# A change to a kernel

A Trainium2 kernel in raw Bass. Each change is traced through the code before it is run; then its result is given, and at the end why.

## The inputs

From the reference program:

~~~python
D_MODEL = 1024
BATCH = 1
SEQ = 512
DEPTH = 2
N_MIXERS = 2
CONV_CHANNELS = D_MODEL
CONV_WIDTH = 31
HEAD_DIM = 64
HEADS_PER_GROUP = 4
DILATION_PAIRS = ((128, 1), (512, 4), (2048, 16))
N_GROUPS = len(DILATION_PAIRS)
N_HEADS = N_GROUPS * HEADS_PER_GROUP
D_ATTN = N_HEADS * HEAD_DIM
N_BUCKETS = 32
REL_MAX_DISTANCE = 2048
D_FF = -(-8 * D_MODEL // (3 * 256)) * 256
EPS = 1e-6
N_CONV_LAYERS = (DEPTH + 1) // 2
N_ATTN_LAYERS = DEPTH // 2
NEG_INF = -1e30
DEPTH_2 = 1
RET_HEADS = 8
DSA_HEADS = 8
RET_WIDTH = RET_HEADS * HEAD_DIM
DSA_WIDTH = DSA_HEADS * HEAD_DIM
MIX_WIDTH = RET_WIDTH + DSA_WIDTH
IDX_HEADS = 8
IDX_DIM = 64
TOPK_MAX = 256
RET_CHUNK = 128
Q_BLOCK = 128
D_FF_2 = 2816
CONV_WIDTH_2 = 3
ROPE_THETA = 10000.0
IN_SIZES = (RET_WIDTH, RET_WIDTH, RET_WIDTH, RET_WIDTH,
            DSA_WIDTH, HEAD_DIM, HEAD_DIM,
            IDX_HEADS * IDX_DIM, IDX_DIM, IDX_HEADS)
_drawn_inputs = setup_inputs
def setup_inputs(seed=0):
    out = dict(first_inputs(seed))
    for name, value in second_inputs(seed + 1).items():
        if name != "x":
            out[name + "_2"] = value
    return out
def setup_inputs(seed=0):
    import zlib
    import numpy as np
    out = dict(_drawn_inputs(seed))
    spreads = {}
    factors = {'conv_b_pw1': 2.685,
     'conv_ln_b': 3.103,
     'mix_norm_post_2': 3.507,
     'ffn_norm_pre_2': 3.483,
     'ffn_norm_post_2': 5.084,
     'conv_b_2': 7.058}
    for name, (base, spread) in spreads.items():
        noise = np.random.default_rng([zlib.crc32(name.encode()), seed]).standard_normal(out[name].shape)
        drawn = base * np.exp(spread * noise) if base else spread * noise
        out[name] = __import__('jax').numpy.asarray(drawn.astype(out[name].dtype))
    for name, factor in factors.items():
        out[name] = (out[name] * factor).astype(out[name].dtype)
    return out
~~~

## The kernel

This version passes the check below. Parts that the changes do not touch are left out, as marked.

~~~python
import concourse.bass as bass
from concourse import mybir
from concourse.alu_op_type import AluOpType as ALU
from contextlib import ExitStack
F32 = mybir.dt.float32
F32R = mybir.dt.float32r
ACT = mybir.ActivationFunctionType
AX = mybir.AxisListType
P = 128
SEQ = 512
D_MODEL = 1024
DT = D_MODEL // P
# ... lines 13 to 87 left out
INP_KINDS = ["kv", "iq", "iq", "aq", "aq", "rk", "rq", "rv", "rk", "rq", "rv", "rg", "rg"]
INP_BANKS = [(2, 3), (0, 1), (6, 7)] + [(0, 1)] * 9 + [(0, 3)]
# ... lines 90 to 103 left out
class Layer:
    def __init__(self, name, n, kt, base):
        self.name, self.n, self.kt, self.base = name, n, kt, base
# ... lines 107 to 109 left out
    def v(self, mult=1, add=0):
# ... lines 111 to 134 left out
def build(nc, a, out):
    layers, base = {}, 0
    for name, n, kt in LAYERS:
        layers[name] = Layer(name, n, kt, base)
        base += n
    units = base
    order = [layers[x[0]] for x in LAYERS]
    kts = [l.kt for l in order for _ in range(l.n)]
# ... lines 143 to 147 left out
    with ctx:
# ... lines 149 to 166 left out
        cmat = sb("cmat", [P, 9, P])
# ... lines 168 to 250 left out
        PS = [ctx.enter_context(nc.psum_tensor(f"PS{i}", [P, SEQ], F32)) for i in range(8)]
        AUX = PS[4:8]
# ... lines 253 to 257 left out
        ident, ones, swap, dup, dupswap, headsum = (cmat[:, i, :] for i in range(6))
        sel = [cmat[0:GROUP_HEADS, 6 + i, :] for i in range(2)]
        later = cmat[:, 8, :]
# ... lines 261 to 287 left out
        const2_in = sem("const2_in")
# ... lines 289 to 297 left out
        acc_free = sem("acc_free")
        x_ready = sem("x_ready")
# ... lines 300 to 368 left out
        f_applied = sem("f_applied")
# ... lines 370 to 436 left out
        def _(sp):
            def load(L, src, j):
                u = j.plus(L.base)
# ... lines 440 to 495 left out
                        if j - 4 in ROPE_UNITS:
                            swap_halves(j - 4)
                        if j == 10:
                            decay(0)
                            decay(1)
                        load(L, a["inp"], At(j))
                    swap_halves(9)
                    continue
                if L.name == "wout":
                    for j in range(L.n):
                        if j == 1:
                            decay(2)
                            decay(3)
                        load(L, a["wout"], At(j))
                    continue
                steps(sp, L.n, lambda j: load(L, a[L.name], j))
            for m in (0, 2, 6, 4):
                if m >= DT - POOL_LAST:
                    sp.wait_ge(x_pool, m - DT + POOL_LAST + 1)
                else:
                    sp.wait_ge(x_ready, 48 + m + 1)
                sp.dma_start(out[:, m, :], X[:, m, :]).then_inc(out_done[0], 16)
            for i in range(2):
                sp.wait_ge(out_done[i], 16 * (DT // 2))
        @block.tensor
        def _(pe):
            def after(made, base):
                return lambda k: (made, base + k + 1)
            def product(b, kt, half, k, x_hi, x_lo, bank=None, first=0, last=None):
                dst = PS[2 * b + half if bank is None else bank]
                last = kt - 1 if last is None else last
                c = k * COLS + half * P
                wh, wl = W_hi[b][:, c:c + P], W_lo[b][:, c:c + P]
                nc.tensor.matmul(dst[:], wh, x_hi[:, k, :], start=(k == first), stop=False)
                nc.tensor.matmul(dst[:], wh, x_lo[:, k, :], start=False, stop=False)
                return nc.tensor.matmul(dst[:], wl, x_hi[:, k, :], start=False, stop=(k == last))
            def products(b, kt, half, x_hi, x_lo, between=None):
                for k in range(kt):
                    last = product(b, kt, half, k, x_hi, x_lo)
                    if between is not None and k % 2 and k < kt - 1:
                        between()
                last.then_inc(acc_ready, 1)
                if between is not None:
                    between()
            def both_halves(b, kt, x_hi, x_lo, ready):
                for k in range(kt):
                    pe.wait_ge(*ready(k))
                    for half in range(2):
                        last = product(b, kt, half, k, x_hi, x_lo)
                        if k == kt - 1:
                            last.then_inc(acc_ready, 1)
            def unit(L, j, x_hi, x_lo, ready=None, between=None, beside_second=None):
                u = j.plus(L.base)
                pe.wait_ge(w_lo, u.v(1, 1))
                if u.i is not None or u.c >= 2:
                    pe.wait_ge(acc_free, u.v(1, -1))
                if ready is not None:
                    both_halves(u.parity, L.kt, x_hi, x_lo, ready)
                    return
                products(u.parity, L.kt, 0, x_hi, x_lo, between)
                products(u.parity, L.kt, 1, x_hi, x_lo, between or beside_second)
            def rms_sum(n):
                if n:
                    pe.wait_ge(std_made, n)
                pe.wait_ge(ss_made, SS_BASE[n] + SS_ADDS[n])
                nc.tensor.matmul(AUX[0][:], ones, SSUM[:], start=True, stop=True).then_inc(stat_ready, 1)
            def token_sum(n):
                pe.wait_ge(std_made, n)
                for part in range(3):
                    if part == 0:
                        pe.wait_ge(ss_made, SS_BASE[n] + SS_ADDS[n])
                    else:
                        pe.wait_ge(sq_made, 8 * n + 6 + part)
                    src = (SSUM, SQ[:, 0, :], SQ[:, 1, :])[part]
                    for b in range(4):
                        last = nc.tensor.matmul(AUX[0][:, b:b + 1], tokens(src, b), ones[:, 0:1],
                                                start=(part == 0 and b == 0), stop=(part == 2 and b == 3))
                last.then_inc(stat_ready, 1)
            def first_sum():
                pe.wait_ge(ss_made, SS_ADDS[MIX0])
# ... lines 576 to 581 stand in the diff
                last.then_inc(made, 1)
            def linear(name, x_hi=H_hi, x_lo=H_lo, ready=None, norm=None, beside_last=None):
                L = layers[name]
                def step(j):
                    first = j.i is None and j.c == 0
                    last = j.i is None and j.c == L.n - 1
                    unit(L, j, x_hi, x_lo, ready if first else None, None, beside_last if last else None)
                    if first and norm is not None:
                        rms_sum(norm)
                steps(pe, L.n, step, first=1)
            pe.wait_ge(const_in, 16)
            def bias_products():
                pe.wait_ge(tab_in, 32)
                pe.wait_ge(pads_set, 2)
                pe.wait_ge(const2_in, 16)
                pe.wait_ge(acc_free, layers["pw2"].base)
                for g in range(3):
                    nc.tensor.matmul(PS[1 + g][0:GROUP_HEADS, 0:DIAG], table[:, GROUP_HEADS * g:GROUP_HEADS * (g + 1)],
                                     onehot[:, g, :], start=True, stop=True).then_inc(fvec_ps, 1)
            def conv_tap(n):
                m, t = PE_TAPS[n]
                p = [x for x, _ in PE_TILES].index(m)
                c, x = n // CHUNK, n % CHUNK
                if n == 0:
                    pe.wait_ge(std_made, 1)
                if n in (0, *PE_ENDS):
                    pe.wait_ge(u_lo, p + 1)
                    pe.wait_ge(r_copied, COPIED_NORMS.index(MIX0) + 1)
                    if p == 2:
                        pe.wait_ge(conv_pe_taken, 1)
                if x == 0:
                    pe.wait_ge(diag_made, c + 1)
                d_hi, d_lo = D_hi[c % 3][:, x, :], D_lo[c % 3][:, x, :]
                x_hi, x_lo = UP_hi[:, p % 2, t:t + SEQ], UP_lo[:, p % 2, t:t + SEQ]
                nc.tensor.matmul(AUX[p % 2][:], d_hi, x_hi, start=n in (0, *PE_ENDS), stop=False)
                nc.tensor.matmul(AUX[p % 2][:], d_hi, x_lo, start=False, stop=False)
                nc.tensor.matmul(AUX[p % 2][:], d_lo, x_hi, start=False, stop=t == CONV_WIDTH - 1).then_inc(conv_pe, 1)
            L = layers["pw1"]
            for k in range(L.kt):
                if k == 0:
                    pe.wait_ge(first_lo, 1)
                if k == DT // 2:
                    pe.wait_ge(w_lo, 1)
                pe.wait_ge(h_lo_made, k + 1)
                for half in range(2):
                    last = product(0, L.kt, half, k, H_hi, H_lo)
                    if k == L.kt - 1:
                        last.then_inc(acc_ready, 1)
            for j in range(1, L.n):
                pe.wait_ge(w_lo, j + 1)
                if j >= 2:
                    pe.wait_ge(acc_free, j - 1)
                for half in range(2):
                    for k in range(L.kt):
                        last = product(j % 2, L.kt, half, k, H_hi, H_lo)
                        if k == L.kt - 1:
                            last.then_inc(acc_ready, 1)
                        g = SLOTS * j + 8 * half + k
                        if g == SUM0_AT:
                            first_sum()
                        if g == SPREAD0_AT:
                            pe.wait_ge(r_made, MIX0 + 1)
                            token_spread(AUX[1], r_ps)
                        if g >= FIRST_TAP and g % 2 == 0:
                            conv_tap((g - FIRST_TAP) // 2)
            for n in range(TAPS_INSIDE, len(PE_TAPS)):
                conv_tap(n)
                if n == 55:
                    bias_products()
            pe.wait_ge(acc_free, L.n)
            pe.wait_ge(ln_sum, len(MEAN_POOL) - 1)
            nc.tensor.matmul(PS[0][:], ones, SSUM[:], start=True, stop=False)
            pe.wait_ge(conv_made, MADE.index(5) + 1)
            nc.tensor.matmul(PS[0][:], ones, CV[:, 5, :], start=False, stop=False)
            pe.wait_ge(conv_made, MADE.index(6) + 1)
            nc.tensor.matmul(PS[0][:], ones, CV[:, 6, :], start=False, stop=False)
            pe.wait_ge(conv_made, MADE.index(7) + 1)
            nc.tensor.matmul(PS[0][:], ones, CV[:, 7, :], start=False, stop=True).then_inc(ln_sum_ready, 1)
            pe.wait_ge(fvec_made, 3)
            for n, m in enumerate(LN_SUMS):
                if m == LN_PAIR:
                    pe.wait_ge(xc_made, DT + 1)
# ... lines 664 to 669 stand in the diff
                pe.wait_ge(acc_free, L.base)
                for k in range(L.kt + 1):
                    if k < L.kt:
                        pe.wait_ge(h_lo_made, H_BASE[FFN_PRE] + k + 1)
                        for half in range(2):
                            last = product(L.base % 2, L.kt, half, k, H_hi, H_lo)
                            if k == L.kt - 1:
                                last.then_inc(acc_ready, 1)
                    if k:
                        last = product(1 - L.base % 2, L.kt, 0, k - 1, H_hi, H_lo)
                        if k == L.kt:
                            last.then_inc(acc_ready, 1)
                for k in range(L.kt):
                    last = product(1 - L.base % 2, L.kt, 1, k, H_hi, H_lo)
                    if k == L.kt - 1:
                        last.then_inc(acc_ready, 1)
                    if k == 3:
                        pe.wait_ge(ss_made, SS_BASE[FFN_PRE] + SS_ADDS[FFN_PRE])
                        pe.wait_ge(std_made, FFN_PRE)
                        for b in range(4):
                            tok = nc.tensor.matmul(AUX[0][:, b:b + 1], tokens(SSUM, b), ones[:, 0:1], start=(b == 0), stop=(b == 3))
                        tok.then_inc(stat_ready, 1)
                pe.wait_ge(w_lo, L.base + 3)
                for half in range(2):
                    for k in range(L.kt):
                        last = product(L.base % 2, L.kt, half, k, H_hi, H_lo, 6 + half)
                        if k == L.kt - 1:
                            last.then_inc(acc_ready, 1)
                        if half == 0 and k == 2:
                            pe.wait_ge(r_made, FFN_PRE + 1)
                            token_spread(AUX[1], r_ps)
            def feed_forward(l, norm):
                if norm == FFN_PRE:
                    L = layers[f"gu{l}a"]
                    three_units(L)
                    steps(pe, L.n, lambda j: None if j.i is None and j.c < 3 else unit(L, j, H_hi, H_lo), first=3)
                else:
                    linear(f"gu{l}a", ready=after(h_lo_made, H_BASE[norm]), norm=norm)
                linear(f"dn{l}a", HID_hi, HID_lo, ready=after(hid_lo_made, gu_base[f"gu{l}a"]))
                linear(f"gu{l}b")
                linear(f"dn{l}b", HID_hi, HID_lo, ready=after(hid_lo_made, gu_base[f"gu{l}b"]))
            feed_forward(0, FFN0)
            L = layers["qkv"]
            S_BANK, T_BANK, PV_BANK, ROW_BANK = PS[2:4], PS[4:6], PS[6], PS[7]
            def evicted(kind, t):
                return 2 * QKV_UNITS.index((kind, t // 2)) + t % 2 + 1
            def value_transposes(t):
                pe.wait_ge(qkv_made, evicted("v", t))
                if t in (2, 4):
                    pe.wait_ge(row_made, t // 2)
                elif t:
                    pe.wait_ge(v_tok, t)
                for b in range(4):
                    last = nc.tensor.transpose(ROW_BANK[:, b * P:(b + 1) * P], tokens(VQK[:, t, :], b), ident)
                last.then_inc(v_t, 1)
            def dilated_scores(n):
                t, blks = JOBS[n]
                pe.wait_ge(qkv_made, evicted("k", t | 1))
                if n:
                    pe.wait_ge(l_made, 2 * n)
                for blk, c, w, keys in blks:
                    for i in range(2):
                        lo = HD * i
                        k = VQK[lo:lo + HD, 12 + t, :]
                        k = k[:, P * keys[0]:P * (keys[-1] + 1)] if t < 2 else tokens(k, blk)
                        last = nc.tensor.matmul(S_BANK[i][:, c:c + w], tokens(VQK[lo:lo + HD, 6 + t, :], blk), k,
                                                start=True, stop=True)
                        if blk == blks[-1][0]:
                            last.then_inc(s_made, 1)
            def chunks(n):
                return [(blk, c + P * i, key) for blk, c, w, keys in JOBS[n][1] for i, key in enumerate(keys)]
            def dilated_transposes(n):
                if n == 0:
                    pe.wait_ge(std_made, MIX1 + 1)
                for i in range(2):
                    pe.wait_ge(e_made, 2 * n + i + 1)
                    if n:
                        pe.wait_ge(pt_made, 2 * n + i - 1)
                    for x, (blk, c, key) in enumerate(chunks(n)):
                        last = nc.tensor.transpose(T_BANK[i][:, x * P:(x + 1) * P], LE[:, 2 * (n % 2) + i, c:c + P], ident)
# ... lines 750 to 773 left out
            def spread(t):
# ... lines 775 to 779 left out
                for b in range(4):
                    for i in range(2):
                        h = 4 * b + 2 * (t % 2) + i
                        last = nc.tensor.matmul(T_BANK[t % 2][HD * i:HD * (i + 1), b * P:(b + 1) * P],
                                                RW[:, t // 2, h:h + 1].to_broadcast([P, HD]), ident, start=True, stop=True)
# ... lines 785 to 800 left out
            for j in range(1, L.n):
                u = L.base + j
                pe.wait_ge(w_lo, u + 1)
                if j == 1:
                    pe.wait_ge(acc_free, u - 1)
# ... lines 806 to 814 left out
            pe.wait_ge(w_lo, L.base + 1)
            pe.wait_ge(l_made, 16)
            for k in range(L.kt):
# ... lines 818 to 825 left out
                for half in range(2):
                    last = product(L.base % 2, L.kt, half, k, HID_hi, HID_lo)
# ... lines 828 to 833 left out
            def kv_transposes():
                pe.wait_ge(std_made, FINAL + 1)
                for i in range(2):
                    pe.wait_ge(inp_taken, i + 1)
                    for b in range(4):
                        last = nc.tensor.transpose(AUX[i][:, b * P:(b + 1) * P], A2[i][:, b * P:(b + 1) * P], ident)
                    last.then_inc(kv_tr, 1)
            def index_scores(p):
# ... lines 842 to 848 left out
                for i in range(2):
                    lo, w = HD * i, P * (b + 1)
                    nc.tensor.matmul(AUX[(2 * p + i) % 4][:, 0:w], IQ[lo:lo + HD, t, b * P:(b + 1) * P],
# ... lines 852 to 854 left out
                w = P * (b + 1)
                if n == 0:
                    pe.wait_ge(idx_rel, 24)
                else:
                    pe.wait_ge(a_e, 2 * n)
                if b == 0:
                    pe.wait_ge(rope_made, 5 + t)
                for i in range(2):
                    nc.tensor.matmul(S_BANK[i][:, 0:w], AQ[HD * i:HD * (i + 1), t, b * P:(b + 1) * P],
                                     KK[HD * i:HD * (i + 1), 0:w], start=True, stop=True).then_inc(a_s, 1)
            def dsa_transposes(n, i):
                b, t = DSA_JOBS[n]
                pe.wait_ge(a_p, 2 * n + i + 1)
                if i:
                    pe.wait_ge(a_pt, 2 * n + 1)
                elif n:
                    pe.wait_ge(oa_made, n)
                for c in range(b + 1):
                    last = nc.tensor.transpose(TO_BANK[:, c * P:(c + 1) * P], E2[:, i, c * P:(c + 1) * P], ident)
                last.then_inc(a_pt_ps, 1)
            def dsa_values(n):
                b, t = DSA_JOBS[n]
                pe.wait_ge(a_pt, 2 * n + 2)
                for c in range(b + 1):
                    for i in range(2):
                        last = nc.tensor.matmul(TO_BANK[HD * i:HD * (i + 1), 0:P], AV[:, c, :],
                                                PT2[:, i, c * P:(c + 1) * P], start=(c == 0), stop=(c == b))
                last.then_inc(a_o, 1)
            def rv_transposes(n):
                pe.wait_ge(inp_taken, 2 * (7 if n < 2 else 10) + n % 2 + 1)
                if n >= 2:
                    pe.wait_ge(rd_made, 16)
                src = T4[(2 if n < 2 else 0) + n % 2]
                for b in range(4):
                    last = nc.tensor.transpose(RS_BANK[n % 2][:, b * P:(b + 1) * P], src[:, b * P:(b + 1) * P], ident)
                last.then_inc(rv_ps, 1)
            def ret_scores(n):
                t, mb = RET_JOBS[n]
                if n % 4 == 0:
                    pe.wait_ge(rv_tok, 2 if t < 2 else 4)
                    pe.wait_ge(rope_made, (11, 12, 15, 16)[t])
                if n:
                    pe.wait_ge(rd_made, 2 * n)
                for i in range(2):
                    lo = HD * i
                    nc.tensor.matmul(RS_BANK[i][:, 0:SEQ - P * mb], RQK[lo:lo + HD, 4 + t, P * mb:P * (mb + 1)],
                                     RQK[lo:lo + HD, t, P * mb:SEQ], start=True, stop=True).then_inc(rs_ps, 1)
            def ret_values(n):
                t, mb = RET_JOBS[n]
                pe.wait_ge(rd_made, 2 * n + 2)
                if mb == 0 and t:
                    pe.wait_ge(rstd, t)
                for i in range(2):
                    lo, c = HD * i, HD * (2 * t + i)
                    last = nc.tensor.matmul(RO_BANK[lo:lo + HD, P * mb:SEQ], RVT[:, mb, c:c + HD],
                                            A2[i][:, 0:SEQ - P * mb], start=(mb == 0), stop=(mb == 3))
                last.then_inc(ro_ps, 1)
            def head_sum(t):
                pe.wait_ge(r_sq, t + 1)
                pe.wait_ge(r_out, t + 1)
                nc.tensor.matmul(RO_BANK[:], headsum, SSUM[:], start=True, stop=True).then_inc(rsum_ps, 1)
            def beside(g):
                if g == STAT_AT:
                    pe.wait_ge(ssum2, 8)
                    nc.tensor.matmul(AUX[1][:], ones, SSUM2[:], start=True, stop=True).then_inc(stat2_ready, 1)
                    rms_sum(FINAL)
                if g == KV_AT:
                    kv_transposes()
                if g in INDEX_AT:
                    index_scores(INDEX_AT.index(g))
                if g in RV_AT:
                    rv_transposes(RV_AT.index(g))
                if g in HEADSUM_AT:
                    head_sum(HEADSUM_AT.index(g))
                if g in RET_LAST_AT:
                    ret_values(4 * RET_LAST_AT.index(g) + 3)
                if g in RET_AT:
                    n = RET_AT.index(g)
                    if n % 4:
                        ret_values(n - 1)
# ... lines 935 to 940 stand in the diff
                if r == 2 and 1 <= q <= 16:
                    dsa_transposes(q - 1, 1)
                if r == 4 and 1 <= q <= 16:
                    dsa_values(q - 1)
            unit(L, At(0), H_hi, H_lo, after(h_lo_made, H_BASE[FINAL]))
            for j in range(1, L.n):
                u = L.base + j
                pe.wait_ge(w_lo, u + 1)
                if j == 1:
                    pe.wait_ge(acc_free, u - 1)
                for half in range(2):
                    if j == 3:
                        pe.wait_ge(inp_taken, 2 + half + 1)
                    if j >= 4:
                        pe.wait_ge(inp_taken, 2 * (j - 1) + half + 1)
                    if (j, half) == (12, 1):
                        pe.wait_ge(a_e, 32)
                    for k in range(L.kt):
                        last = product(u % 2, L.kt, half, k, H_hi, H_lo, INP_BANKS[j][half])
                        if k == L.kt - 1:
                            last.then_inc(acc_ready, 1)
                        beside(SLOTS * j + 8 * half + k)
            L = layers["wout"]
            pe.wait_ge(w_lo, L.base + 1)
            pe.wait_ge(inp_taken, 25)
            for k in (4, 5, 6, 7, 0, 1, 2, 3):
                if k < 4:
                    pe.wait_ge(m_lo_made, k + 1)
                else:
                    pe.wait_ge(a_lo_made, k - 3)
                for half in range(2):
                    last = product(L.base % 2, L.kt, half, k, H_hi, H_lo, first=4, last=3)
# ... lines 973 to 981 stand in the diff
            token_spread(AUX[1], r_ps)
            token_spread(AUX[2], r_ps)
        def split_hi(act, L, j):
            u = j.plus(L.base + 2)
            if u.i is None and u.c >= units:
                return
            kt = L.kt if u.i is not None else kts[u.c]
            hi_of(act, u, kt)
        def hi_of(act, u, kt):
            b = u.parity
            n = kt * COLS
            act.wait_ge(raw_in[b], u.half(16, 16))
            if u.i is not None or u.c >= 2:
                act.wait_ge(acc_ready, u.v(2, -2))
            nc.scalar.activation(W_hi[b][:, 0:n], W_raw[b][:, 0:n], ACT.Copy).then_inc(w_hi, 1)
        @block.scalar
        def _(act):
            act.dma_start(cmat[:, 0:2, :], a["cmat"][:, 0:2, :]).then_inc(const_in, 16)
            act.wait_ge(gain_in, 16)
            act.wait_ge(eps_set, 2)
            warms = [0]
            def warm_table(function):
                if warms[0]:
                    act.wait_ge(warmed, warms[0])
                nc.scalar.activation(warm[:, 0:1], epst[:], function).then_inc(warmed, 1)
                warms[0] += 1
            def h_hi(n, gain, m):
                if n:
                    act.wait_ge(x_ready, m.v(1, X_BASE[n] + 1))
                if n == FFN0 and m.i is None and m.c == 0:
                    act.wait_ge(rows_out, 16)
                dst = H_hi[:, bass.ds(m.v(), 1), :].rearrange("p o n -> p (o n)")
                src = X[:, bass.ds(m.v(), 1), :].rearrange("p o n -> p (o n)")
                scale = vec(gain, m) if gain is not None else FG[:, bass.ds(m.v(), 1)]
                nc.scalar.activation(dst, src, ACT.Copy, scale=scale).then_inc(h_hi_made, 1)
            def square(n, m, src=None):
                if src is None:
                    src = X[:, bass.ds(m.v(), 1), :].rearrange("p o n -> p (o n)")
                first = m.i is None and m.c == 0
                i = m.v(1, SS_BASE[n] - 2) if m.i is not None or m.c >= 2 else SS_BASE[n]
                if i if isinstance(i, int) else True:
                    act.wait_ge(ss_made, i)
                if first and n:
                    act.wait_ge(stat_ready, n)
                if first and n == FFN0:
                    act.wait_ge(ln_sum_ready, 1)
                dst = SSUM[:] if first else SQ[:, m.parity, :]
                nc.scalar.activation(dst, src, ACT.Square).then_inc(sq_made, 1)
                if n == FINAL:
                    dst = SSUM2[:] if first else SQ2[:, m.parity, :]
                    if m.i is not None or m.c >= 3:
                        act.wait_ge(ssum2, m.v(1, -2))
                    nc.scalar.activation(dst, src, ACT.Square, scale=vec("final", m)).then_inc(ssum2_sq, 1)
            def token_std(n):
                act.wait_ge(stat_ready, n + 1)
                nc.scalar.activation(STD4[:], AUX[0][:, 0:4], ACT.Sqrt, bias=epst[:], scale=1.0 / D_MODEL).then_inc(std_made, 1)
            def std(n):
                act.wait_ge(stat_ready, n + 1)
                nc.scalar.activation(STD[:], AUX[0][:], ACT.Sqrt, bias=epst[:], scale=1.0 / D_MODEL).then_inc(std_made, 1)
            def first_square(m):
                nc.scalar.activation(FIRST_SQ[m], X[:, m, :], ACT.Square).then_inc(sq_made, 1)
            warm_table(ACT.Sqrt)
            act.wait_ge(first_in, 16)
            nc.scalar.activation(W_hi[0][:, 0:FIRST_COLS], W_raw[0][:, 0:FIRST_COLS], ACT.Copy).then_inc(w_half, 1)
            for m in range(0, DT, 2):
                if m == 2:
                    act.wait_ge(raw_in[0], 16)
                    nc.scalar.activation(W_hi[0][:, FIRST_COLS:2 * FIRST_COLS], W_raw[0][:, FIRST_COLS:2 * FIRST_COLS],
                                         ACT.Copy).then_inc(w_hi, 1)
                act.wait_ge(x_in[m // 2], 16)
                h_hi(MIX0, "norm_mix0", At(m))
                h_hi(MIX0, "norm_mix0", At(m + 1))
                if m >= 2:
                    first_square(m - 2)
                    first_square(m - 1)
            hi_of(act, At(1), kts[1])
            first_square(DT - 2)
            first_square(DT - 1)
            act.wait_ge(vec_in, 16)
            act.dma_start(cmat[:, 2:9, :], a["cmat"][:, 2:9, :]).then_inc(const2_in, 16)
# ... lines 1062 to 1064 left out
            def take_conv():
                act.wait_ge(conv_pe, PE_ENDS[0])
                m = PE_TILES[0][0]
                nc.scalar.activation(CV[:, m, :], AUX[0][:], ACT.Identity, bias=vec("b_dw", m)).then_inc(conv_pe_taken, 1)
# ... lines 1069 to 1084 left out
            def diagonals(c):
# ... lines 1086 to 1089 left out
                for x, (m, t) in enumerate(PE_TAPS[CHUNK * c:CHUNK * (c + 1)]):
                    for dst, tap in ((D_hi, tap_hi), (D_lo, tap_lo)):
                        w = tap[:, t * DT + m:t * DT + m + 1].bitcast(F32)
                        last = nc.scalar.activation(dst[c % 3][:, x, :], ident, ACT.Copy, scale=w)
# ... lines 1094 to 1097 left out
            def beside_pw1(g):
                j, s = divmod(g, SLOTS)
                if s == 0:
                    if j == 1:
# ... lines 1102 to 1104 left out
                        nc.scalar.activation(R[:], AUX[1][:], ACT.Copy).then_inc(r_copied, 1)
# ... lines 1106 to 1177 left out
            def last_hi(part):
                u = At(layers["wout"].base + layers["wout"].n + 1)
# ... lines 1180 to 1227 left out
            def keys_first(n):
                w = P * sum(len(keys) for _, _, _, keys in JOBS[n][1])
# ... lines 1230 to 1271 left out
            def raw_copy(j, half):
                i = RAW_UNITS.index(j)
                act.wait_ge(acc_ready, 2 * (L.base + j) + half + 1)
# ... lines 1275 to 1284 left out
            def index_relu(p):
# ... lines 1286 to 1288 left out
                for n in (2 * p, 2 * p + 1):
# ... lines 1290 to 1295 left out
                    nc.scalar.activation(buf[n % 4], AUX[n % 4][:, 0:w], ACT.Relu).then_inc(idx_rel, 1)
# ... lines 1297 to 1344 left out
            def beside(g):
                if g == STAT_AT:
                    act.wait_ge(stat2_ready, 1)
                    nc.scalar.activation(STD[:], AUX[1][:], ACT.Sqrt, bias=eps2t[:], scale=1.0 / D_MODEL).then_inc(std2_made, 1)
                    act.wait_ge(stat_ready, FINAL + 1)
                    nc.scalar.activation(RF[:], AUX[0][:], ACT.Sqrt, bias=epst[:], scale=1.0 / D_MODEL).then_inc(std_made, 1)
# ... lines 1351 to 1385 left out
            def mixed_hi(k):
# ... lines 1387 to 1389 left out
                else:
                    act.wait_ge(acc_ready, 2 * (L.base + L.n))
# ... lines 1392 to 1406 left out
            def conv_gate_steps(name, j0, norm=None):
                L, q0 = layers[name], gu_base[name]
                def step(j):
                    if norm is None or j.i is not None or j.c != 1:
                        split_hi(act, L, j)
                    if j.i is None and j.c == 0 and norm is not None:
# ... lines 1413 to 1415 left out
                        nc.scalar.activation(R[:], AUX[1][:], ACT.Copy).then_inc(r_copied, 1)
# ... lines 1417 to 1434 left out
            nc.scalar.activation(R[:], AUX[2][:], ACT.Copy).then_inc(r_copied, 1)
# ... lines 1436 to 1442 left out
        def _(pool):
# ... lines 1444 to 1492 left out
            pool.wait_ge(acc_ready, 2 * (L.base + L.n))
# ... lines 1494 to 1556 left out
        def _(dve):
# ... lines 1558 to 1570 left out
            def split_lo(L, j):
                u = j.plus(L.base + 2)
# ... lines 1573 to 1608 left out
            def conv(count, upto):
                while count and todo and todo[0][0] < upto:
                    m, t = todo.pop(0)
                    acc = AUX[2 + t % 2][:]
# ... lines 1613 to 1626 left out
                    if t == CONV_WIDTH - 1:
                        dve.wait_ge(conv_step, taken_steps[0])
                        nc.vector.tensor_tensor(CV[:, m, :], CV[:, m, :], AUX[3][:], ALU.add).then_inc(conv_made, 1)
                        dve.wait_ge(conv_made, MADE.index(m) + 1)
            def conv_join(p):
# ... lines 1632 to 1634 left out
                nc.vector.tensor_tensor(CV[:, m, :], CV[:, m, :], AUX[p % 2][:], ALU.add).then_inc(conv_made, 1)
# ... lines 1636 to 1647 left out
            for j in range(L.n):
                u = At(L.base + j)
# ... lines 1650 to 1660 left out
                nc.vector.tensor_tensor(T_u[:], PS[2 * b][:], R[:], ALU.mult).then_inc(acc_free, 1)
                dve.wait_ge(gate_act, j + 1)
                dve.wait_ge(acc_free, j + 1)
# ... lines 1664 to 1702 left out
            def add_steps(name, x0, norm=None, gain=None, bias=None):
                L = layers[name]
                def step(j):
                    u = j.plus(L.base)
# ... lines 1707 to 1721 left out
                    nc.vector.sem_inc(acc_free, 1)
# ... lines 1723 to 1727 left out
            def gate_steps(name, norm=None):
                L, q0 = layers[name], gu_base[name]
                def step(j):
                    u = j.plus(L.base)
# ... lines 1732 to 1737 left out
                    nc.vector.tensor_tensor(T_u[:], PS[2 * b + 1][:], R[:], ALU.mult).then_inc(acc_free, 1)
                    dve.wait_ge(acc_free, u.v(1, 1))
# ... lines 1740 to 1758 left out
            def taken_qkv(j, half):
                kind, g = QKV_UNITS[j]
                m = QKV_TILES[kind] + 2 * g + half
                dve.wait_ge(acc_ready, 2 * (L.base + j) + half + 1)
                nc.vector.tensor_tensor(permuted(VQK[:, m, :], g), by_step(PS[QKV_BANKS[j] + half][:], g),
                                        by_step(R[:], g), ALU.mult).then_inc(qkv_made, 1)
                if half:
                    dve.wait_ge(qkv_made, 2 * j + 2)
                    nc.vector.sem_inc(acc_free, 1)
# ... lines 1768 to 1801 left out
            def take_pair(t):
                dve.wait_ge(pv_done, 1 + max(n for n, (x, _) in enumerate(JOBS) if x == t))
# ... lines 1804 to 1890 left out
            def taken(j, half):
                dve.wait_ge(acc_ready, 2 * (L.base + j) + half + 1)
                kind, bank = INP_KINDS[j], PS[INP_BANKS[j][half]]
# ... lines 1894 to 1906 left out
                if kind == "aq":
                    i = nc.vector.scalar_tensor_tensor(out=dst, in0=bank[:], scalar=-HD ** -0.5, in1=scale, op0=ALU.mult, op1=ALU.mult)
                else:
                    i = nc.vector.tensor_tensor(dst, bank[:], scale[:] if scale is R else scale, ALU.mult)
                i.then_inc(inp_taken, 1)
                if half:
                    dve.wait_ge(inp_taken, 2 * j + 2)
                    nc.vector.sem_inc(acc_free, 1)
# ... lines 1915 to 1934 left out
            def kv_tokens():
                dve.wait_ge(kv_tr, 1)
                nc.vector.tensor_copy(AV[:], AUX[0][:].rearrange("p (b n) -> p b n", b=4)[:, :, HD:2 * HD]).then_inc(av_made, 1)
                dve.wait_ge(kv_tr, 2)
                nc.vector.tensor_scalar(IW[:], AUX[1][:].rearrange("p (b n) -> p b n", b=4)[:, :, HD:HD + 8],
# ... lines 1940 to 2050 left out
            def y_steps(name, y0, add):
                L = layers[name]
                def step(j):
                    u = j.plus(L.base)
# ... lines 2055 to 2068 left out
                    nc.vector.sem_inc(acc_free, 1)
# ... lines 2070 to 2083 left out
            def last_lo(part):
                u = At(layers["wout"].base + layers["wout"].n + 1)
# ... lines 2086 to 2092 left out
            def add_normed(n, gain, k, tiles, split):
# ... lines 2094 to 2104 left out
                for m in range(tiles):
                    if m >= 2 or k:
                        dve.wait_ge(x_ready, 40 + 8 * k + m - 1 if m >= 2 else 48)
                    t = AUX[2 + m % 2] if split else PS[2 + m % 2]
                    nc.vector.scalar_tensor_tensor(out=t[:], in0=Y[:, m, :], scalar=vec(gain, m), in1=AUX[1][:],
# ... lines 2110 to 2117 left out
            def conv_gate_steps(name, j0, norm=None):
                L, q0 = layers[name], gu_base[name]
                q = q0 - 44
                def step(j):
                    u = j.plus(L.base)
                    b = u.parity
                    first = j.i is None and j.c == 0 and norm is not None
                    bank = 6 if j.i is None and j.c == 2 and norm is not None else 2 * b
# ... lines 2126 to 2132 left out
                    for i in range(2):
                        dve.wait_ge(acc_ready, u.v(2, 1 + i))
                        nc.vector.tensor_tensor(GP[:, i, 2:SEQ + 2], PS[bank + i][:], R[:], ALU.mult).then_inc(g3_in, 1)
                    dve.wait_ge(g3_in, j.v(2, 2 * q + 2))
                    nc.vector.sem_inc(acc_free, 1)
# ... lines 2138 to 2153 left out
def constants(np):
    f = np.float32
    cmat = np.zeros((P, 9, P), f)
    p = np.arange(P)
    cmat[p, 0, p] = 1
    cmat[:, 1] = 1
    cmat[(p // HD) * HD + (p + HD // 2) % HD, 2, p] = 1
    cmat[p % HD, 3, p] = 1
    cmat[(p + HD // 2) % HD, 4, p] = 1
    cmat[:, 5] = p[:, None] // HD == p[None, :] // HD
    for i in range(2):
        cmat[2 * i + p // HD, 6 + i, p] = 1
    cmat[:, 8] = p[None, :] > p[:, None]
# ... lines 2167 to 2190 left out
    return {"to_tokens": to_tokens, "masks": masks.reshape(P, 8), "cmat": cmat, "onehot": onehot, "rotary": rotary.astype(f), "decay": np.ascontiguousarray(decay.transpose(1, 0, 2)).astype(f)}
def kernel(**inputs):
# ... lines 2193 to 2241 left out
    arrays["vecs"] = np.concatenate([tiles(parts[n]) for n, _ in VECS if n in parts] + [arrays.pop("masks")], 1)
# ... lines 2243 to 2251 left out
~~~

## The check

Each version is built for the chip and then run in the instruction-level simulator with its race detector on. The run must end, and the outputs must be finite and agree with the reference within bounds. A version can fail by a data race, a semaphore race, a deadlock, NaN or inf, wrong values, a read of memory that it has not written, or a refusal by the build. The simulator fills memory that was never written with NaN and refuses most reads of bytes that still belong to an earlier tile.

## Change 1, to the kernel above

~~~diff
--- before.py
+++ after.py
@@ -576,6 +576,9 @@
                 for b in range(4):
                     last = nc.tensor.matmul(AUX[0][:, b:b + 1], tokens(SSUM, b), ones[:, 0:1], start=(b == 0), stop=(b == 3))
                 last.then_inc(stat_ready, 1)
+            def idle_products(bank, n):
+                for _ in range(n):
+                    nc.tensor.matmul(bank[:], ident, cmat[:, 0:4, :].rearrange("p a b -> p (a b)"), start=True, stop=True)
             def token_spread(bank, made):
                 for b in range(4):
                     last = nc.tensor.matmul(tokens(bank, b), R4[:, b:b + 1].to_broadcast([P, P]), ident, start=True, stop=True)
@@ -664,6 +667,8 @@
                 else:
                     pe.wait_ge(xc_sq, m + 1)
                 nc.tensor.matmul(PS[1][:], ones, LN_SQ[m % 4], start=(n == 0), stop=(n == len(LN_SUMS) - 1)).then_inc(ln_var_ready, 1)
+            pe.wait_ge(const2_in, 16)
+            idle_products(PS[2], 7)
             linear("pw2", HID_hi, HID_lo, ready=after(ln_lo_made, 0))
             def three_units(L):
                 pe.wait_ge(w_lo, L.base + 2)
@@ -935,6 +940,8 @@
                     ret_scores(n)
                 q, r = divmod(g - DSA_AT, DSA_STRIDE)
                 if r == 0 and 1 <= q <= 16:
+                    if q == 1:
+                        idle_products(PS[6], 4)
                     dsa_transposes(q - 1, 0)
                 if r == 1 and 0 <= q < 16:
                     dsa_scores(q)
@@ -973,9 +980,13 @@
                     if k == 3:
                         last.then_inc(acc_ready, 1)
             steps(pe, L.n, lambda j: None if j.i is None and j.c == 0 else unit(L, j, H_hi, H_lo), first=1)
+            u = L.base + L.n - 1
+            pe.wait_ge(acc_free, u)
+            idle_products(PS[2 * ((u + 1) % 2)], 1)
             token_sum(MIX_POST)
             pe.wait_ge(r_made, MIX_POST + 1)
             token_spread(AUX[1], r_ps)
+            idle_products(PS[2 * ((u + 1) % 2)], 3)
             feed_forward(2, FFN_PRE)
             token_sum(FFN_POST)
             pe.wait_ge(r_made, FFN_POST + 1)
~~~

### Trace

1. Hunks in order.
 - Hunk 1 adds `idle_products(bank, n)`: n matmuls with stationary `ident`, moving `cmat[:, 0:4, :]` flattened, output a whole bank, `start=True, stop=True`, no increment.
 - Hunk 2 adds a PE wait `const2_in` ≥ 16 and 7 products into PS[2] before `pw2`.
 - Hunk 3 adds 4 products into PS[6] before `dsa_transposes(0, 0)`.
 - Hunk 4 adds a wait `acc_free` ≥ u after `wout`, 1 product before `token_sum(MIX_POST)` and 3 after its `token_spread`, into `PS[2 * ((u + 1) % 2)]`.

2. Are the operands legal? `cmat` is [128, 9, 128], so 0:4 flattens contiguously to 128×512. The output is 512 fp32 = 2048 bytes, exactly one bank, as the Trainium skill's PSUM page permits. `ident` already serves as stationary and moving operand, and both new operands come from the same tensor, so dtypes match. Legal.

3. Who writes those bytes? Slices 0:2 arrive with `const_in`, awaited by `pe.wait_ge(const_in, 16)`. Slices 2 and 3 arrive with `cmat[:, 2:9, :]` and `.then_inc(const2_in, 16)`. The new wait precedes the first call; `bias_products` had already waited for it. The later calls follow in PE program order. Nothing printed rewrites `cmat`. Closed.

4. Hunk 2: is PS[2] still being read? `pw1` unit 7 uses parity 1, PS[2] and PS[3]. Its reader `T_u[:], PS[2 * b][:]` increments `acc_free`, and PE has passed `pe.wait_ge(acc_free, L.n)`. `bias_products` then wrote PS[1], PS[2], PS[3]; before the LN variance sums PE passes `pe.wait_ge(fvec_made, 3)`, the count of all three vectors. The mean and variance live in PS[0] and PS[1].

5. Who uses PS[2] after the idle products? `pw2` starts at base 8, assuming 2048/256 units in `pw1`, so its first unit writes PS[0] and PS[1]. Unit 9 opens PS[2] with `start=(k == first)`, which overwrites; PE issues both streams in order, and the skill states that matmuls complete in order. Could layer-norm application use PS[2] as scratch between? Those lines are left out; no printed line does. No failure is shown.

6. Hunk 3: banks. `index_scores` covers `AUX[(2 * p + i) % 4]`, including PS[6], read by ACT's Relu. `dsa_scores(0)` runs at q=0, r=1, before q=1, r=0, and waits `idx_rel` ≥ 24. Three blocks of four pairs would make 24; `INDEX_AT` is left out, so the total is not printed. Projection unit 2 also uses (6, 7), evicted as `inp_taken` 5 and 6; unit 4 waits for 7 and 8, later than both. The kv transposes use PS[4] and PS[5].

7. Could PS[6] hold a live accumulation? The definitions of `TO_BANK`, `RS_BANK` and `RO_BANK` are left out. At q=1, r=0 no earlier DSA transpose or value product exists, so a `TO_BANK` at PS[6] holds nothing. `dsa_transposes(0, 0)` has no bank-release wait for n=0, i=0, only `a_p` ≥ 1; the bank must therefore be released by what precedes, and `idx_rel` is awaited on PE already. The idle products come before the `a_p` wait but after that one. They also do not depend on `E2`. If PS[6] belonged to retention instead, its start relative to q=1 would matter; that is not printed.

8. Hunk 4: numbers. Counts implied by the shapes: 8 + 4 + 30 + 9 + 4 + 30 + 13 = 98 as `wout` base; the odd `inp` base 85 agrees with `INP_BANKS[0] = (2, 3)`. With n = 4, u = 101 and the bank is PS[0], that of unit 100. `acc_free` ≥ 101 means units 0 to 100 are evicted. Unit 101 sits in PS[2] and PS[3] and is untouched.

9. Can that wait hang? Unit 101 needed `acc_free` ≥ 100; the DVE eviction of unit 100 depends on its `acc_ready`, already issued. Waiting for 101 asks nothing of the later stream. No cycle.

10. Do the 3 products after `token_spread` collide with `add_normed`? DVE then reads AUX[1] and writes `AUX[2 + m % 2]` or `PS[2 + m % 2]`: banks 6, 7 or 2, 3. PS[0] is none of these. With parity odd it would have been PS[2], but step 8 gives PS[0]. `three_units` later opens PS[0] with `start=True` on PE, in order.

11. Do has_written clears hurt? Each idle product fills its own bank, and no other group is open in PS[0] or PS[2] there. The name `u` is reassigned after its last outer use; helpers bind their own.

12. No fault appears in printed lines. The riskiest access is PS[6] in hunk 3, closed as far as shown by `pe.wait_ge(idx_rel, 24)`; the hidden bank map and layer-norm scratch leave some doubt. The forecast is a pass.

Verdict before the run: it passes the check (chance of passing: 80 in 100).

### Result

The version passed the check. It also gave the right result on a Trainium2 chip.

## Why change 1 passed

A near version failed with a data race:

~~~text
PsumBankConflict: PSUM bank conflict (core 0): DVE WRITE(PS6) and the earlier PE WRITE(PS6) both use PSUM bank 6, partitions 0-31, and nothing orders them: the earlier instruction is PE instruction #5948 and engine DVE is only synchronized with PE instructions through #5945.
Prior Instruction I-5857 :  PE Matmult out=[dt.float32@PS6_set:[[512, 128], [1, 512]]] in=[dt.float32@cmat_58_set:[[1152, 128], [1, 512]], dt.float32@cmat_58_set:[[1152, 128], [1, 128]]] start_tensor_calc=True stop_tensor_calc=True tile_size=(128, 128) tile_position=(0, 0) 
[cut]
~~~

From that version to this one:

~~~diff
--- before.py
+++ after.py
@@ -981,9 +981,11 @@
                         last.then_inc(acc_ready, 1)
             steps(pe, L.n, lambda j: None if j.i is None and j.c == 0 else unit(L, j, H_hi, H_lo), first=1)
-            idle_products(AUX[2], 1)
+            u = L.base + L.n - 1
+            pe.wait_ge(acc_free, u)
+            idle_products(PS[2 * ((u + 1) % 2)], 1)
             token_sum(MIX_POST)
             pe.wait_ge(r_made, MIX_POST + 1)
             token_spread(AUX[1], r_ps)
-            idle_products(AUX[2], 3)
+            idle_products(PS[2 * ((u + 1) % 2)], 3)
             feed_forward(2, FFN_PRE)
             token_sum(FFN_POST)
~~~

The riskiest place is the three products after `token_spread(AUX[1], r_ps)`. DVE may then start `add_normed`, which reads `AUX[1]` and writes `AUX[2 + m % 2]` or `PS[2 + m % 2]`: banks 6 and 7, or 2 and 3. The products carry no increment, so the signal of the spread does not tell DVE that they ended. Placed there and without an increment that DVE waits for, they must therefore use another bank.

The near version wrote `AUX[2]`, which is PS[6]. Its message shows a PE product over `cmat` and a DVE write in bank 6; DVE knows PE only through #5945, while the write is #5948. That fits the third product after the spread's last matmul. The DVE line is likely the `add_normed` write, since the message as printed does not show it.

This version takes `PS[2 * ((u + 1) % 2)]`. The shapes give `wout` base 98, so u = 101 and the bank is PS[0], outside both choices. `pe.wait_ge(acc_free, u)` orders the write after the eviction of unit 100, the bank's last reader; without that wait the outcome is not run. Unit 102 later reopens PS[0] with `start=(k == first)` on PE, whose matmuls complete in order.

The rule, two engines never unordered in one bank and quadrant, is on the Trainium skill's PSUM page, and the message applies it.

The trace in hindsight. The forecast was right. Steps 8 and 10 decided it: the sum 8 + 4 + 30 + 9 + 4 + 30 + 13 = 98 recounts, u = 101, and PS[0] lies outside both scratch choices. Step 2 says more than is printed: the printed matmuls and transposes pass `ident` only as the last, moving operand, so its use as a stationary operand is new here; the build accepted it. Step 12 called PS[6] in hunk 3 the riskiest access, while the near version failed at the products of hunk 4. 

Steps 5, 6 and 7 rested on left-out lines: the layer-norm scratch, `INDEX_AT`, and the definitions of `TO_BANK`, `RS_BANK` and `RO_BANK`. The pass, with the race detector on, shows no conflict there in the simulator; it does not reveal the hidden bank map. Step 10 left the value of `split` open; the near version's bank 6 makes the `AUX` choice likely.

To carry over. When matmuls without an increment are added behind the last signalled one, list the PSUM banks that other engines touch once that signal arrives, and check that the added writes use none of them and wait for their own bank's last reader.
